# A change to a kernel

A Trainium2 kernel in Tile. Each change is traced through the code before it is run; then its result is given, and at the end why.

## The inputs

From the reference program:

~~~python
D_MODEL = 1024
BATCH = 1
SEQ = 512
DEPTH = 2
GRID_W = 64
CTX_LEN = 256
HEAD_DIM = 64
D_FF = 4 * D_MODEL
NORM_EPS = 1e-6
ROPE_BASE = 10000.0
NEG_INF = -1e30
GROUP_W = D_MODEL // 4
D_MIX = 4 * GROUP_W
NA_HEADS = GROUP_W // HEAD_DIM
WIN_H = 8
WIN_W = 16
NA_QBLK_W = 16
NA_KSPAN_W = 32
SWA_HEADS = GROUP_W // HEAD_DIM
SWA_KV_HEADS = 2
SWA_WINDOW = 128
SWA_BLOCK = 128
MLA_HEADS = 4
MLA_Q_LORA = 256
MLA_KV_LORA = 128
MLA_NOPE = 64
MLA_ROPE = 32
MLA_V = GROUP_W // MLA_HEADS
MLA_BLOCK = 128
SSD_INNER = GROUP_W
SSD_HEAD_DIM = 64
SSD_HEADS = SSD_INNER // SSD_HEAD_DIM
SSD_GROUPS = 2
SSD_STATE = 128
SSD_CONV = 5
SSD_CHUNK = 128
SSD_CONV_CH = SSD_INNER + 2 * SSD_GROUPS * SSD_STATE
NA_IN = 3 * NA_HEADS * HEAD_DIM
SWA_IN = (SWA_HEADS + 2 * SWA_KV_HEADS) * HEAD_DIM
MLA_IN = MLA_Q_LORA + MLA_KV_LORA + MLA_ROPE
SSD_IN = SSD_INNER + SSD_CONV_CH + 2 * SSD_HEADS
N_IN = NA_IN + SWA_IN + MLA_IN + SSD_IN
kernel_name = "hybrid_parallel_groups_dit_block"
~~~

The reference program's inputs, by name, type and shape:

~~~text
x: float32 [1, 512, 1024]
c: float32 [1, 1024]
ctx: float32 [1, 256, 1024]
c_ctx: float32 [1024]
w_mod: float32 [2, 1024, 6144]
b_mod: float32 [2, 6144]
g_norm1: float32 [2, 1024]
w_in: float32 [2, 1024, 2728]
na_rpb: float32 [2, 4, 15, 31]
swa_sink: float32 [2, 4]
mla_g_q: float32 [2, 256]
mla_g_kv: float32 [2, 128]
mla_w_uq: float32 [2, 256, 384]
mla_w_ukv: float32 [2, 128, 512]
ssd_conv_w: float32 [2, 5, 768]
ssd_conv_b: float32 [2, 768]
ssd_dt_bias: float32 [2, 2, 4]
ssd_a_log: float32 [2, 2, 4]
ssd_d: float32 [2, 4]
ssd_g_norm: float32 [2, 256]
w_out: float32 [2, 1024, 1024]
g_norm2: float32 [2, 1024]
w_mlp1: float32 [2, 1024, 4096]
w_mlp2: float32 [2, 4096, 1024]
g_final: float32 [1024]
~~~

## The kernel

This version passes the check below. Parts that the changes do not touch are left out, as marked.

~~~python
from contextlib import ExitStack, nullcontext
import concourse.bass as bass
import concourse.tile as tile
from concourse import mybir
from concourse._compat import with_exitstack
F32 = mybir.dt.float32
F32R = mybir.dt.float32r
I32 = mybir.dt.int32
AF = mybir.ActivationFunctionType
ALU = mybir.AluOpType
AX = mybir.AxisListType
P = 128
KD = 8
SEQ = 512
CTX = 256
T = SEQ + CTX
DEPTH = 2
EPS = 1e-6
BIG = 1e30
GW = 64
GH = 8
IN_BLOCKS = (
    [("xbc", i, 1952 + 128 * i) for i in range(6)]
    + [("z", i, 1696 + 128 * i) for i in range(2)]
    + [("cq", i, 1280 + 128 * i) for i in range(2)]
    + [("ckv", 0, 1536)]
    + [("sq", i, 768 + 128 * i) for i in range(2)]
    + [("sk", 0, 1024)]
    + [("nq", i, 128 * i) for i in range(2)]
    + [("nk", i, 256 + 128 * i) for i in range(2)]
)
BLK = {(g, i): n for n, (g, i, _) in enumerate(IN_BLOCKS)}
NB = 424
VEC = {}
_at = 0
for _n, _w in (("b_mod", 48), ("g1", 8), ("g2", 8), ("gf", 8), ("g_q", 2), ("g_kv", 1), ("conv_b", 6),
               ("conv_w", 30), ("ssd_g", 2), ("d_skip", 2), ("sink", 4), ("a_log", 8), ("dt_bias", 8)):
    VEC[_n] = (_at, _at + _w)
    _at += _w
NVEC = _at
MPROJ = 3
MLAG = (7, 1)
LOWU = (0, 0)
LOWD = (0, 0)
MV = (2, 1)
NU = 40
OS, OM, ON, OD = 0, 2, 4, 6
REUSE = 2
SUMS = 0
CTXQ = 0
AFTER = 1
WARM = 32
NAHEAD = (3, 5)
PACE = (6, 6, 6)
NRM = ((1, 1), (0, 0))
LATE = 0
SSDN = (11, 11)
OUTN = (13, 13)
MLAN = (0, 3)
PROJN = (6, 11)
CONVN = (11, 12)
BACK = (0, 1, 0, 2, 1, 2, 1, 1)
PVM = 1
SLAG = 0
SHARE = ((0.6, 0.8, 0.9), (0.6, 0.7, 0.8))
SR = (1, 1, 1)
QORD = (0, 1, 2)
QF = 1
NQ = 2
ECE = (1,)
WTE = 0
WAE = 0
PN = (1, 3)
RS = (0.723552284, -3.06928058, 2.75650997, -0.653713922, 0.893529892)
CON = {}
_at = 0
for _n, _w in (("ident", 128), ("sel", 2), ("up", 128), ("lo", 128), ("perm_s", 128), ("perm_m", 128),
               ("band", 384), ("krc", 128), ("krs", 128)):
    CON[_n] = (_at, _at + _w)
    _at += _w
NCON = _at
NFIRST = CON["sel"][1]
@with_exitstack
def kernel_body(ctx: ExitStack, tc: tile.TileContext, D: dict, out: bass.AP, dbg=None):
    nc = tc.nc
    V = nc.vector
    A = nc.scalar
    G = nc.gpsimd
    PE = nc.tensor
    counter = [0]
    def nm(s):
        counter[0] += 1
        return f"{s}_{counter[0]}"
    cp = ctx.enter_context(tc.tile_pool(name="cp", bufs=1))
    wp = ctx.enter_context(tc.tile_pool(name="wp", bufs=3))
    up = ctx.enter_context(tc.tile_pool(name="up", bufs=NU))
    kp = ctx.enter_context(tc.tile_pool(name="kp", bufs=1))
    sp = ctx.enter_context(tc.tile_pool(name="sp", bufs=2))
    ps_s = ctx.enter_context(tc.tile_pool(name="ps_s", bufs=4, space=bass.MemoryType.PSUM))
    ps_t = ctx.enter_context(tc.tile_pool(name="ps_t", bufs=4, space=bass.MemoryType.PSUM))
    def unit(tag, name, dtype=F32):
        if tag == "u":
            return up.tile([P, T], dtype, tag="u", name=name)
        return kp.tile([P, 776], dtype, tag=tag, name=name, bufs={"pr": 4, "pT": 3, "q": 4}[tag])
    def pss():
        return ps_s.tile([P, 512], F32, tag="s", name=nm("pS"))
    def pst():
        return ps_t.tile([P, 512], F32, tag="t", name=nm("pt"))
    con = cp.tile([P, NCON], F32, tag="con", name="con")
    G.dma_start(con[:, :NFIRST], D["con"][:, :NFIRST])
    cv = {k: con[:, a:b] for k, (a, b) in CON.items()}
    ident = cv["ident"]
    ones = cp.tile([P, P], F32, tag="ones", name="ones")
    V.memset(ones, 1.0)
    zero = cp.tile([P, 1], F32, tag="zero", name="zero")
    V.memset(zero, 0.0)
    vecs = []
    for l in range(DEPTH):
        t = cp.tile([P, NVEC], F32, tag=f"vec{l}", name=f"vec{l}")
        G.dma_start(t, D["vec"][l])
        vecs.append({k: t[:, a:b] for k, (a, b) in VEC.items()})
        vecs[l]["conv"] = t[:, VEC["conv_b"][0]:VEC["conv_w"][1]]
    craw = cp.tile([P, KD, 2], F32, tag="craw", name="craw")
    nc.sync.dma_start(craw, D["cT"])
    cact = cp.tile([P, KD, 32], F32, tag="cact", name="cact")
    V.memset(cact, 0.0)
    cth = cp.tile([P, KD, 2], F32, tag="cth", name="cth")
    A.activation(cth, craw, AF.Tanh, scale=0.5)
    V.tensor_scalar(craw, craw, 0.5, None, ALU.mult)
    V.scalar_tensor_tensor(cact[:, :, 0:2], cth, 1.0, craw, ALU.add, ALU.mult)
    mods = [cp.tile([P, 48, 2], F32, tag=f"mod{l}", name=f"mod{l}") for l in range(DEPTH)]
    gsc = [cp.tile([P, 2, KD, 2], F32, tag=f"gsc{l}", name=f"gsc{l}") for l in range(DEPTH)]
    def scales(l, i):
        g = gsc[l][:, i]
        V.tensor_scalar(g, mods[l][:, 8 + 24 * i:16 + 24 * i, :], 1.0, None, ALU.add)
        V.tensor_tensor(g, g, vecs[l][f"g{i + 1}"][:, :, None].to_broadcast([P, KD, 2]), ALU.mult)
    def mod_sums(l, b0=0):
        steps = []
        for at in range(b0, 48, 6):
            nb = min(6, 48 - at)
            box = []
            W = nb * P
            for k in range(KD):
                def step(at=at, W=W, k=k, box=box):
                    w = (wp.tile([P, T], F32, tag="wr", name=nm("wm")) if l else unit("u", nm("wm")))[:, :W]
                    nc.sync.dma_start(w, D["w_mod"][l, k * P:(k + 1) * P, at * P:at * P + W])
                    if k == 0:
                        box.extend(unit("pT" if l else "u", nm("ma"))[:, :W] for _ in range(2))
                    for i, a in enumerate(box):
                        if k == 0:
                            V.tensor_scalar(a, w, cact[:, k, i:i + 1], None, ALU.mult)
                        else:
                            V.scalar_tensor_tensor(a, w, cact[:, k, i:i + 1], a, ALU.mult, ALU.add)
                steps.append((len(steps), step))
            def total(W=W, box=box):
                ps, n = pst(), W // 2
                for g in range(4):
                    PE.matmul(ps[32 * g:32 * g + 32, 0:n], ones[:, 0:32],
                              box[g // 2][:, (g % 2) * n:(g % 2) * n + n], start=True, stop=True)
                box[:] = [unit("q", nm("msb"))]
                A.copy(box[0][:, 0:n], ps[:, 0:n])
            def turned(at=at, nt=nb // 2, box=box):
# ... lines 163 to 171 left out
                for i in range(2):
                    if at < 16 + 24 * i <= at + 2 * nt:
                        scales(l, i)
            late = MLAG[l]
            steps.append((len(steps) + late, total))
            steps.append((len(steps) + late + 3, turned))
        return [f for _, f in sorted(steps, key=lambda x: x[0])]
    def split_w(raw, shape, pool, th, tl, bufs=None, low=V):
        kw = {"bufs": bufs} if bufs else {}
        wh = pool.tile(shape, F32R, tag=th, name=nm(th), **kw)
        wl = pool.tile(shape, F32R, tag=tl, name=nm(tl), **kw)
        A.copy(wh, raw)
        low.tensor_tensor(wl, raw, wh.bitcast(F32), ALU.subtract)
        return wh, wl
    def load_w(src, nk, low=V):
        raw = wp.tile([P, nk, P], F32, tag="wr", name=nm("wr"))
        nc.sync.dma_start(raw, src)
        return split_w(raw, [P, nk, P], wp, "wh", "wl", low=low)
    def segs_of(full):
        return [(0, 0, SEQ), (1, SEQ, CTX)] if full else [(0, 0, SEQ)]
    def dense(src, acts, segs, evac, ks=range(KD), w=None, low=V):
        k0, nk = min(ks), max(ks) - min(ks) + 1
        wh, wl = w or load_w(src[:, k0:k0 + nk, :], nk, low)
        for s, c0, n in segs:
            ps = pst()
            mm = [(wh, 0, k) for k in ks] + [(wl, 0, k) for k in ks] + [(wh, 1, k) for k in ks]
            for i, (w, a, k) in enumerate(mm):
                PE.matmul(ps[:, :n], w[:, k - k0, :], acts[k][a][:, c0:c0 + n],
                          start=i == 0, stop=i == len(mm) - 1)
            evac(s, c0, n, ps[:, :n])
        return wh, wl
    def merge(*gens):
        gens = [[g, 0, n] for g, n in gens]
        while gens:
            g = min(gens, key=lambda x: (x[1] + 0.5) / x[2])
            try:
                next(g[0])
                g[1] += 1
            except StopIteration:
                gens.remove(g)
    def rsqrt_small(y, ss, n, tag):
        v = sp.tile([P, n], F32, tag=tag + "v", name=nm("rsv"))
        q = sp.tile([P, n], F32, tag=tag + "q", name=nm("rsq"))
        V.tensor_scalar(y.bitcast(I32), ss.bitcast(I32), -0.5, 1597463007.0, ALU.mult, ALU.add)
        V.scalar_tensor_tensor(v, y, RS[0], y, ALU.mult, ALU.mult)
        V.tensor_tensor(v, v, ss, ALU.mult)
        V.scalar_tensor_tensor(q, v, RS[1], v, ALU.add, ALU.mult)
        V.scalar_tensor_tensor(v, v, RS[3], v, ALU.add, ALU.mult)
        V.scalar_tensor_tensor(y, q, RS[2], y, ALU.add, ALU.mult)
        V.scalar_tensor_tensor(y, v, RS[4], y, ALU.add, ALU.mult)
    def rstd_col(sq, width, n_feat, bank=pst):
        nt = width // P
        pst_ = bank()
        for t in range(nt):
            for i, x in enumerate(sq):
                PE.matmul(pst_[:, t:t + 1], x[:, t * P:(t + 1) * P], ones[:, 0:1], start=i == 0,
                          stop=i == len(sq) - 1)
        ss = sp.tile([P, nt], F32, tag=f"ss{nt}", name=nm("ss"))
        V.tensor_scalar(ss, pst_[:, :nt], 1.0 / n_feat, EPS, ALU.mult, ALU.add)
        rs = sp.tile([P, nt], F32, tag=f"rs{nt}", name=nm("rs"))
        rsqrt_small(rs, ss, nt, f"r{nt}")
        return rs
    def bcast(rs, width, bank=pst):
        pb = bank()
        for t in range(width // P):
            PE.transpose(pb[:, t * P:(t + 1) * P], rs[:, t:t + 1].to_broadcast([P, P]), ident)
        return pb
    def norm_seg(h, c0, n, order, acts, gs=None, shift=None, r=0, scale=None, final=None):
        cs = slice(c0, c0 + n)
        sq = []
        for i, d in enumerate(order):
            q = unit("q", nm("sq"))
            A.activation(q[:, :n], h[d][:, cs], AF.Square)
            if scale is not None:
                A.activation(h[d][:, cs], h[d][:, cs], AF.Copy, scale=scale[:, d:d + 1])
            if 0 < i < KD - (LATE if scale is None else 2):
                G.tensor_tensor(sq[0][:, :n], sq[0][:, :n], q[:, :n], ALU.add)
            else:
                sq.append(q)
            yield
        rs = rstd_col(sq, n, 1024)
        yield
        pb = bcast(rs, n)
        yield
        if final is not None:
            for d in order:
                final(d, cs, pb[:, :n])
                yield
            return
        if not acts:
            acts.extend((unit("u", nm("ah"), F32R), unit("u", nm("al"), F32R)) for _ in range(KD))
        for d in range(KD):
            t = unit("pr", nm("xn"))
            V.scalar_tensor_tensor(t[:, :n], h[d][:, cs], gs[:, d, r:r + 1], pb[:, :n], ALU.mult, ALU.mult)
            ah, al = acts[d][0][:, cs], acts[d][1][:, cs]
            if d % PN[1] < PN[0]:
                A.activation(t[:, :n], t[:, :n], AF.Identity, bias=shift[:, d, r:r + 1])
                A.copy(ah, t[:, :n])
                G.tensor_tensor(al, t[:, :n], ah.bitcast(F32), ALU.subtract)
            else:
                A.activation(ah, t[:, :n], AF.Identity, bias=shift[:, d, r:r + 1])
                V.scalar_tensor_tensor(al, t[:, :n], shift[:, d, r:r + 1], ah.bitcast(F32), ALU.add, ALU.subtract)
            yield
    def split_o(o, pieces):
        ah, al = unit("u", nm("oh"), F32R), unit("u", nm("ol"), F32R)
        return (ah, al), [lambda cs=slice(c0, c0 + n): (
            A.copy(ah[:, cs], o[:, cs]),
            V.tensor_tensor(al[:, cs], o[:, cs], ah[:, cs].bitcast(F32), ALU.subtract)) for _, c0, n in pieces]
    def split_all(o, pieces):
        parts, steps = split_o(o, pieces)
        for f in steps:
            f()
        return parts
    def dump(name, a):
        if dbg is not None and name in dbg:
            nc.sync.dma_start(dbg[name], a)
    turn = [0.0, 0.74]
    def evac(dst, src):
        turn[0] += turn[1]
        if turn[0] >= 1.0:
            turn[0] -= 1.0
            A.copy(dst, src)
        else:
            V.tensor_copy(dst, src)
    anchors = []
    LAG = 2
    def behind(fn, lag=LAG):
        if len(anchors) >= lag:
            with tc.issue_after(anchors[-lag]):
                fn()
        else:
            fn()
    def attend(q, k, parts, sinks, vt, put, sgn=-1.0, paired=False):
        tabs = len(parts) > 1
        nkt = sum(n for _, n, _ in parts) // P
        probs = []
        m2 = sp.tile([P, 2], F32, tag="m2", name=nm("m2"), bufs=4)
        s2 = sp.tile([P, 2], F32, tag="s2", name=nm("s2"), bufs=4)
        def terms(a):
            if not isinstance(q[a], tuple):
                return [(q[a], k[a])]
            return [(q[a][0], k[a][0]), (q[a][1], k[a][0]), (q[a][0], k[a][1])]
        ats = ([], [])
        if paired:
            off, prev = 0, None
            for k0, n, tab in parts:
                if off == 0 or off + n - b0 > 512:
                    banks, b0 = (pss(), pss()), off
                dst = [banks[a][:, off - b0:off - b0 + n] for a in range(2)]
                nmm = len(terms(0))
                for i in range(nmm):
                    for a in range(2):
                        x, y = terms(a)[i]
                        with (tc.issue_after(prev.ins) if prev else nullcontext()):
                            prev = PE.matmul(dst[a], x, y[:, k0:k0 + n], start=i == 0, stop=i == nmm - 1)
                for a in range(2):
                    ats[a].append((dst[a], off, n, tab))
                off += n
        else:
            for a in range(2):
                off = 0
                for k0, n, tab in parts:
                    if off == 0 or off + n - b0 > 512:
                        bank, b0 = pss(), off
                    dst = bank[:, off - b0:off - b0 + n]
                    mm = terms(a)
                    for i, (x, y) in enumerate(mm):
                        PE.matmul(dst, x, y[:, k0:k0 + n], start=i == 0, stop=i == len(mm) - 1)
                    ats[a].append((dst, off, n, tab))
                    off += n
        for a in range(2):
            pr = unit("pr", nm("pr"))
            at = ats[a]
            mcol = m2[:, a:a + 1]
            if tabs:
                first = BIG if sinks is None else sinks[a]
                for i, (ps, o0, n, tab) in enumerate(reversed(at)):
                    V.tensor_tensor_reduce(pr[:, o0:o0 + n], ps,
                                           zero.to_broadcast([P, n]) if tab is None else tab[a], -sgn,
                                           first if i == 0 else m2x, ALU.add, ALU.min,
                                           mcol if i == len(at) - 1 else (m2x := sp.tile([P, 1], F32, tag="m2x", name=nm("mx"), bufs=4)))
                src = pr[:, :off]
            else:
                ps = at[0][0]
                if sgn < 0:
                    V.tensor_reduce(mcol, ps[:, :off], AX.X, ALU.min)
                else:
                    V.tensor_reduce(mcol, ps[:, :off], AX.X, ALU.max, negate=True)
                if sinks is not None:
                    V.tensor_tensor(mcol, mcol, sinks[a], ALU.min)
                src = ps[:, :off]
            A.activation(pr[:, :off], src, AF.Exp, scale=-1.0 if tabs else sgn, bias=mcol, accum_out=s2[:, a:a + 1])
            if sinks is not None:
                e1 = sp.tile([P, 1], F32, tag="e1", name=nm("e1"), bufs=4)
                A.activation(e1, sinks[a], AF.Exp, scale=-1.0, bias=mcol)
                V.tensor_tensor(s2[:, a:a + 1], s2[:, a:a + 1], e1, ALU.add)
            V.reciprocal(s2[:, a:a + 1], s2[:, a:a + 1])
            if NRM[(not tabs) + 0][a]:
                V.tensor_scalar(pr[:, :off], pr[:, :off], s2[:, a:a + 1], None, ALU.mult)
            else:
                A.activation(pr[:, :off], pr[:, :off], AF.Copy, scale=s2[:, a:a + 1])
            probs.append(pr)
        pts = []
        for a in range(2):
            pT = unit("pT", nm("pT"))
            for g0 in range(0, nkt, 4):
                n = min(4, nkt - g0)
                pt = pst()
                for i in range(n):
                    PE.transpose(pt[:, i * P:(i + 1) * P], probs[a][:, (g0 + i) * P:(g0 + i + 1) * P], ident)
                evac(pT[:, g0 * P:(g0 + n) * P], pt[:, :n * P])
            pts.append(pT)
        pv = pt[:, 384:512] if PVM and nkt % 4 else pst()
        for t in range(nkt):
            for a in range(2):
                last_mm = PE.matmul(pv[64 * a:64 * a + 64, :P], vt(a, t), pts[a][:, t * P:(t + 1) * P],
                                    start=t == 0, stop=t == nkt - 1)
        anchors.append(last_mm.ins)
        put(pv[:, :P])
    dp = ctx.enter_context(tc.tile_pool(name="dp", bufs=1, space=bass.MemoryType.DRAM))
    h = []
    for d in range(KD):
        t = unit("u", nm("h"))
        (nc.sync, nc.scalar)[d % 2].dma_start(t[:, :SEQ], D["hT"][d * P:(d + 1) * P, :SEQ])
        h.append(t)
    todo = mod_sums(0, 16)
    def more(n=1):
        for _ in range(n):
            if todo:
                todo.pop(0)()
    hold_src = [D["hT"][d * P:(d + 1) * P, :] for d in range(KD)]
    acts = []
    oscr = [dp.tile([KD, P, 2, KD, P], F32, tag=f"oscr{l}", name=nm("oscr")) for l in range(DEPTH)]
    def split_ahead(l):
        if l:
            def block(d):
                for i, x in enumerate(load_w(D["w_out"][l, d], KD)):
                    G.dma_start(oscr[l][d, :, i], x.bitcast(F32))
            return [lambda d=d: block(d) for d in range(KD)]
        due = []
        def spill():
            if due:
                d, ks, parts = due.pop()
                for i, x in enumerate(parts):
                    G.dma_start(oscr[l][d, :, i, ks], x.bitcast(F32))
        def half(d, ks):
            spill()
            raw, wh, wl = (unit("u", nm(n), t)[:, 0:512].rearrange("p (k c) -> p k c", c=P)
                           for n, t in (("or", F32), ("oh", F32R), ("ol", F32R)))
            nc.sync.dma_start(raw, D["w_out"][l, d, :, ks])
            A.copy(wh, raw)
            V.tensor_tensor(wl, raw, wh.bitcast(F32), ALU.subtract)
            due.append((d, ks, (wh, wl)))
        return [lambda d=d, k=k: half(d, slice(k, k + 4)) for d in range(KD) for k in (0, 4)] + [spill]
    fetched = [0]
    def fetch_o(l, d, k0, nk):
        fetched[0] += 1
        w = wp.tile([P, 2, nk, P], F32R, tag=("wr", "wh", "wl")[fetched[0] % 3], name=nm("wo"))
        nc.sync.dma_start(w.bitcast(F32), oscr[l][d, :, :, k0:k0 + nk, :])
        return w[:, 0], w[:, 1]
    def first_mod(d):
        ps = pst()
        for k in range(KD):
            if k % 3 == 0:
                w = unit("u", nm("wm"))
                nk = min(3, KD - k)
                nc.sync.dma_start(w[:, :nk * 256], D["w_mod0"][d, :, k:k + nk, :].rearrange("p k c -> p (k c)"))
            g = k % 4
            PE.matmul(ps[32 * g:32 * g + 32, 0:256], cact[:, k, :], w[:, (k % 3) * 256:(k % 3) * 256 + 256],
                      start=k < 4, stop=k >= 4)
        m = unit("q", nm("msb"))
        A.copy(m[:, 0:256], ps[:, 0:256])
        yield
        pt = ps[:, 256:260]
        for i in range(2):
            PE.matmul(pt[:, 2 * i:2 * i + 2], m[:, i * P:(i + 1) * P], cv["sel"], start=True, stop=True)
        mv = mods[0][:, 0:16, :].rearrange("p (i d) r -> p i d r", i=2)[:, :, d, :]
        b = vecs[0]["b_mod"][:, 0:16].rearrange("p (i d) -> p i d", i=2)[:, :, d]
        V.tensor_tensor(mv, pt.rearrange("p (i r) -> p i r", i=2), b[:, :, None].to_broadcast([P, 2, 2]), ALU.add)
        V.tensor_scalar(gsc[0][:, 0, d, :], mods[0][:, 8 + d, :], 1.0, vecs[0]["g1"][:, d:d + 1], ALU.add, ALU.mult)
        yield
    def first_norm(load_b, lat, ctx_):
        pbs = unit("u", nm("pbs"))
        gs, shift = gsc[0][:, 0], mods[0][:, 0:8, :]
        def squares(c0, n, tag):
            acc, late = None, []
            for d in range(KD):
                q = unit(tag, nm("sq"))
                A.activation(q[:, :n], h[d][:, c0:c0 + n], AF.Square)
                if acc is None:
                    acc = q
                elif d < KD - SUMS:
                    V.tensor_tensor(acc[:, :n], acc[:, :n], q[:, :n], ALU.add)
                else:
                    late.append(q)
            return [acc, *late]
        def modulate(d, s, c0, n):
            cs = slice(c0, c0 + n)
            t = unit("pr", nm("xn"))
            V.scalar_tensor_tensor(t[:, :n], h[d][:, cs], gs[:, d, s:s + 1], pbs[:, cs], ALU.mult, ALU.mult)
            A.activation(acts[d][0][:, cs], t[:, :n], AF.Identity, bias=shift[:, d, s:s + 1])
            V.scalar_tensor_tensor(acts[d][1][:, cs], t[:, :n], shift[:, d, s:s + 1],
                                   acts[d][0][:, cs].bitcast(F32), ALU.add, ALU.subtract)
        pw = pst()
        for i in range(WARM):
            PE.matmul(pw[:, :P], ones, ones, start=True, stop=True)
        rs = rstd_col(squares(0, SEQ, "q"), SEQ, 1024)
        fm = [first_mod(d) for d in range(KD)]
        next(fm[0])
        load_b(0)
        pb = bcast(rs, SEQ)
        A.copy(pbs[:, 0:SEQ], pb)
        next(fm[0])
        acts.extend((unit("u", nm("ah"), F32R), unit("u", nm("al"), F32R)) for _ in range(KD))
        modulate(0, 0, 0, SEQ)
        next(fm[1])
        next(fm[1])
        for i in range(KD):
            nc.sync.dma_start(h[i][:, SEQ:T], D["hT"][i * P:(i + 1) * P, SEQ:T])
        modulate(1, 0, 0, SEQ)
        for d in range(KD):
            if d < AFTER:
                lat(d)
            if d + 2 < KD:
                next(fm[d + 2])
                if d % 2 == 0:
                    load_b(d // 2 + 1)
            if d == 4:
                nc.sync.dma_start(con[:, NFIRST:], D["con"][:, NFIRST:])
            if d == CTXQ:
                sq = squares(SEQ, CTX, "pr")
            if d >= AFTER:
                lat(d)
            if d + 2 < KD:
                next(fm[d + 2])
                modulate(d + 2, 0, 0, SEQ)
            if d == CTXQ + 1:
                rs = rstd_col(sq, CTX, 1024)
            if d == CTXQ + 2:
                pb = bcast(rs, CTX)
                V.tensor_copy(pbs[:, SEQ:T], pb[:, :CTX])
                modulate(0, 1, SEQ, CTX)
            if d > CTXQ + 2:
                modulate(d - CTXQ - 2, 1, SEQ, CTX)
                ctx_(d - CTXQ - 3)
        for d in range(KD - CTXQ - 2, KD):
            modulate(d, 1, SEQ, CTX)
            ctx_(d - 1)
        ctx_(KD - 1)
    order = ExitStack()
    order.enter_context(tc.manual_schedule(engines={nc.sync.engine, nc.tensor.engine}))
    def transition(block, norm, parts):
        w, before = {}, iter(())
        for pi, part in enumerate(parts):
            order = range(KD) if pi % 2 == 0 else range(KD - 1, -1, -1)
            now = norm(*part, order)
            for i, d in enumerate(order):
                w[d] = block(d, part, w[d] if pi and i < REUSE else None)
                for _ in range(BACK[i]):
                    next(before, None)
                if i:
                    next(now)
            for _ in before:
# ... lines 535 to 538 left out
    for l in range(DEPTH):
        last = l == DEPTH - 1
        vec = vecs[l]
        full = segs_of(True)
        segs = segs_of(not last)
        parts = [(0, 0, 256), (0, 256, 256)] if last else full
        fine = parts if last else [(0, 0, 256), (0, 256, 256), (1, SEQ, CTX)]
        WS = sum(n for _, _, n in segs)
# ... lines 547 to 550 left out
        dk = kp.tile([P, 6, 40], F32, tag="dk", name=nm("dk"), bufs=1)
        def vtok(t, c0, n):
            return vs[0][:, t * P + c0:t * P + c0 + n]
        acc = [pss()[:, :NB] for _ in range(4)]
        slabs = []
        def slab(pc, tiles, kks=range(2)):
            for kk in kks:
                k = 2 * pc + kk
                for t in tiles:
                    for x, (a, w) in enumerate(((0, 0), (0, 1), (1, 0))):
                        PE.matmul(acc[t], acts[k][a][:, t * P:(t + 1) * P], slabs[pc][w][:, kk, :],
                                  start=k == 0 and x == 0, stop=k == KD - 1 and x == 2)
        def load_b(pc):
            raw = wp.tile([P, 2, NB], F32, tag="wr", name=nm("br"))
            nc.sync.dma_start(raw, D["w_b"][l, pc])
            slabs.append(split_w(raw, [P, 2, NB], wp, "wh", "wl"))
        if l == 0:
            def ctx_(k):
                if k == 0:
                    acc.extend(pst()[:, :NB] for _ in range(2))
                slab(k // 2, (4, 5), [k % 2])
# ... lines 572 to 589 left out
        vscr = dp.tile([T, 256], F32, tag=f"vscr{l}", name=nm("vscr"))
# ... lines 591 to 598 left out
        def in_proj(g, i, sg, fn):
            dense(D["w_a"][l, BLK[g, i]], acts, sg, fn)
            more(MPROJ)
        def copy_to(tile_, scale=None, permute=False):
            def fn(s, c0, n, ps):
                dst = tile_[:, c0:c0 + n]
                src = ps
                if permute and s == 0:
                    dst = tile_[:, 0:SEQ].rearrange("p (c r) -> p r c", r=GH)
                    src = ps.rearrange("p (r c) -> p r c", c=GW)
                if scale is None:
                    evac(dst, src)
                else:
                    A.activation(dst, src, AF.Copy, scale=scale)
            return fn
        def split_to(hi, lo, scale):
            def fn(s, c0, n, ps):
                dst, low = hi[:, c0:c0 + n], lo[:, c0:c0 + n]
                src = ps
                if s == 0:
                    dst, low = (x[:, 0:SEQ].rearrange("p (c r) -> p r c", r=GH) for x in (hi, lo))
                    src = ps.rearrange("p (r c) -> p r c", c=GW)
                A.activation(dst, src, AF.Copy, scale=scale)
                V.scalar_tensor_tensor(low, src, scale, dst.bitcast(F32), ALU.mult, ALU.subtract)
            return fn
        def proj(g, i):
            if SR[1] and g == "nk":
                blocks[g, i] = unit("u", nm(g), F32R), unit("u", nm(g), F32R)
                in_proj(g, i, full, split_to(*blocks[g, i], 1.0))
                return
            blocks[g, i] = unit("u", nm(g))
            in_proj(g, i, segs if g in ("cq", "sq", "nq") else full,
                    copy_to(blocks[g, i], scale={"sq": -0.125, "nq": 0.125}.get(g), permute=g in ("nq", "nk")))
        def small(name):
            return kp.tile([P, 6, 8], F32, tag=name, name=nm(name))
# ... lines 634 to 636 left out
        def time_steps():
# ... lines 638 to 651 left out
            ea = sp.tile([P, 8], F32, tag="ea", name=nm("ea"))
# ... lines 653 to 666 left out
        hconv = sp.tile([P, 36], F32, tag="hconv", name=nm("hconv"))
        V.tensor_scalar(hconv, vec["conv"], 0.5, None, ALU.mult)
        def conv(i):
            sg = full if i < 4 else segs
            W = sum(n for _, _, n in sg)
            raw = unit("q", nm("raw"))
            for c0, n in ((0, 2), (514, 4), (774, 2)):
                G.memset(raw[:, c0:c0 + n], 0.0)
            def put(s, c0, n, ps):
                evac(raw[:, 2 + 4 * s + c0:2 + 4 * s + c0 + n], ps)
            in_proj("xbc", i, sg, put)
            wc = hconv[:, 6:36].rearrange("p (k i) -> p k i", i=6)[:, :, i]
            n = W + 4 * (len(sg) - 1)
            acc = unit("q", nm("acc"))
            A.activation(acc[:, :n], raw[:, 0:n], AF.Identity, scale=wc[:, 0:1], bias=hconv[:, i:i + 1])
            for kk in range(1, 5):
                V.scalar_tensor_tensor(acc[:, :n], raw[:, kk:kk + n], wc[:, kk:kk + 1], acc[:, :n],
                                       ALU.mult, ALU.add)
            A.activation(raw[:, :n], acc[:, :n], AF.Tanh)
            xt_ = unit("u", nm("xbcT"))
            for s, c0, m in sg:
                V.scalar_tensor_tensor(xt_[:, c0:c0 + m], raw[:, c0 + 4 * s:c0 + 4 * s + m], 1.0,
                                       acc[:, c0 + 4 * s:c0 + 4 * s + m], ALU.add, ALU.mult)
            xbcT[i] = xt_
        zs = {}
        def gate_z(i):
            z = unit("u", nm("z"))
            th = unit("q", nm("zt"))
            def put(s, c0, n, ps):
                A.activation(th[:, c0:c0 + n], ps, AF.Tanh, scale=0.5)
                A.activation(z[:, c0:c0 + n], ps, AF.Copy, scale=0.5)
            in_proj("z", i, segs, put)
            V.scalar_tensor_tensor(z[:, :WS], th[:, :WS], 1.0, z[:, :WS], ALU.add, ALU.mult)
            zs[i] = z
        def ssd():
# ... lines 702 to 705 left out
            def piece():
                if not box:
                    su = unit("u", nm("st"))
                    box.extend(su[:, 256 * i:256 * i + 256] for i in range(3))
                return box.pop(0)
            def st(t, g, di, e):
                return S[t, g][:, (2 * di + e) * 64:(2 * di + e) * 64 + 64]
# ... lines 713 to 728 left out
            def state(t, bk, xw):
                pn = pst()
                for g in range(2):
                    PE.matmul(pn[:, g * 256:(g + 1) * 256], bk[:, g * P:(g + 1) * P],
                              xw[:, g].rearrange("p d e f -> p (d e f)"), start=True, stop=True)
                for g in range(2):
                    S[t, g] = piece()
                    evac(S[t, g], pn[:, g * 256:(g + 1) * 256])
            ahead = []
            for t in order_f:
                ahead.append((t, *load(t)))
                if len(ahead) > SLAG:
                    state(*ahead.pop(0))
                yield
# ... lines 743 to 758 left out
            for t in range(WS // P):
                cs = slice(t * P, (t + 1) * P)
                for g in range(2):
                    pc, pb = pss(), pss()
                    BT, CT = xbcT[2 + g], xbcT[4 + g]
# ... lines 764 to 787 left out
                    for i, en in enumerate(ECE):
                        n = 4 // len(ECE)
                        (G, V)[en].tensor_tensor(ec[:, i * n:i * n + n], ec[:, i * n:i * n + n],
                                                 CT[:, None, cs].to_broadcast([P, n, P]), ALU.mult)
                    py = pst()
                    for e in range(2):
# ... lines 794 to 798 left out
                        for i, (a, b) in enumerate(mm):
                            PE.matmul(py[64 * e:64 * e + 64, :P], a, b, start=i == 0, stop=i == len(mm) - 1)
                    y = kp.tile([P, P], F32, tag="y", name=nm("y"), bufs=2)
                    V.scalar_tensor_tensor(y, xbcT[g][:, cs], vec["d_skip"][:, g:g + 1], py[:, :P], ALU.mult, ALU.add)
# ... lines 803 to 821 left out
        def rows(x, a, cs=slice(0, T)):
            if isinstance(x, tuple):
                return tuple(y[64 * a:64 * a + 64, cs] for y in x)
            return x[64 * a:64 * a + 64, cs]
        def split_q(x, n):
            hi, lo = (sp.tile([P, P], F32R, tag=g, name=nm(g), bufs=NQ) for g in ("nqh", "nql"))
            A.copy(hi[0:n], x)
            G.tensor_tensor(lo[0:n], x, hi[0:n].bitcast(F32), ALU.subtract)
            return hi, lo
        def mla():
# ... lines 832 to 861 left out
            krr = kp.tile([P, 6, 32], F32, tag="krr", name=nm("krr"))
            tk = kp.tile([P, 4, 32], F32, tag="tk", name=nm("tk"))
# ... lines 864 to 874 left out
            def put_k(hd, r0, r1, c0, n, ps):
                if not SR[2]:
                    evac(kh[hd][r0:r1, c0:c0 + n], ps)
                    return
                hi, lo = (x[r0:r1, c0:c0 + n] for x in kh[hd])
                A.copy(hi, ps)
                V.tensor_tensor(lo, ps, hi.bitcast(F32), ALU.subtract)
# ... lines 882 to 927 left out
            yield
            if not QF:
                yield from queries()
            for b in range(2):
                om = unit("u", nm("om"))
                for j in range(WS // P):
                    cs = slice(j * P, (j + 1) * P)
                    part = [(0, SEQ, None), (SEQ, CTX, None)] if j < 4 else [(SEQ, CTX, None)]
                    def vt(a, t, b=b, j=j):
                        t, hd = t if j < 4 else 4 + t, 2 * b + a
                        return vm[t // 3][:, (t % 3) * 256 + hd * 64:(t % 3) * 256 + hd * 64 + 64]
                    qs = [qh[2 * b + a][0:96, cs] for a in range(2)]
                    ks = [kh[2 * b + a] for a in range(2)]
                    if SR[2]:
                        qs = [tuple(x[0:96] for x in split_q(x, 96)) for x in qs]
                        ks = [tuple(x[0:96] for x in y) for y in ks]
                    else:
                        ks = [x[0:96] for x in ks]
                    attend(qs, ks,
                           part, None, vt, lambda ps, om=om, cs=cs: evac(om[:, cs], ps))
                    yield
                dump(f"om{l}{b}", om[:, :WS])
                oacts[OM + b] = split_all(om, segs)
        def swa_rope():
# ... lines 952 to 954 left out
            for key in (("sq", 0), ("sq", 1), ("sk", 0)):
# ... lines 956 to 961 left out
                V.tensor_tensor(x[:, :SEQ], x[:, :SEQ], t[:, :SEQ], ALU.add)
                if SR[0] and key[0] == "sk":
                    blocks[key] = split_all(x, full)
                yield
        def swa():
            nsink = sp.tile([P, 4], F32, tag="nsink", name=nm("nsink"))
            V.tensor_scalar(nsink, vec["sink"], -1.0, None, ALU.mult)
            for b in range(2):
                os_ = unit("u", nm("os"))
                for j in range(WS // P):
                    cs = slice(j * P, (j + 1) * P)
                    lo_, hi_ = max(j - 1, 0), min(j + 1, 3)
                    nb = (hi_ - lo_ + 1) * P
                    if j < 4:
                        m0 = (lo_ - (j - 1)) * P
                        tab = cv["band"][:, m0:m0 + nb]
                        part = [(lo_ * P, nb, [tab, tab]), (SEQ, CTX, None)]
                        tiles = list(range(lo_, hi_ + 1)) + [4, 5]
                    else:
                        part, tiles = [(SEQ, CTX, None)], [4, 5]
                    def vt(a, t, tiles=tiles):
                        return vtok(tiles[t], 64 * a, 64)
                    x = blocks["sq", b][:, cs]
                    if SR[0]:
                        x = split_q(x, P)
                    attend([rows(x, a, slice(0, P)) for a in range(2)], [rows(blocks["sk", 0], a) for a in range(2)], part,
                           [nsink[:, hd:hd + 1] for hd in (b, b + 2)], vt,
                           lambda ps, os_=os_, cs=cs: evac(os_[:, cs], ps), paired=True)
                    yield
                dump(f"ob{l}{b}", os_[:, :WS])
                oacts[OS + b] = split_all(os_, segs)
        vnu = []
        def vnap(j, c0, n):
            if not vnu:
                vnu.extend(unit("u", nm("vnap")) for _ in range(3))
                cols = vscr[0:SEQ, :].rearrange("(r c) f -> c r f", c=GW)
                for i, c0_ in enumerate((0, 16, 32, 48, 8, 24, 40)):
                    G.dma_start(vnap(i, 0, 256), cols[c0_:c0_ + 16])
                for i in range(2):
                    G.dma_start(vnap(7 + i, 0, 256), vscr[SEQ + i * P:SEQ + (i + 1) * P, :])
            return vnu[j // 3][:, (j % 3) * 256 + c0:(j % 3) * 256 + c0 + n]
        tabs = {}
        def na_tables(b):
            for i in range(2):
                tt = unit("u", nm("tab"))
                nc.sync.dma_start(tt, D["na_tab"][l, b, :, i * T:(i + 1) * T])
                tabs[b, i] = tt
                yield
        def na():
            for b in range(2):
                on = unit("u", nm("on"))
                for j in range(WS // P):
                    cs = slice(j * P, (j + 1) * P)
                    if j < 4:
                        tt = [2 * (1, 0, 0, 2)[j] + a for a in range(2)]
                        tt = [tabs[b, i // 3][:, (i % 3) * 256:(i % 3) * 256 + 256] for i in tt]
                        part, tiles = [((0, 64, 192, 256)[j], 256, tt), (SEQ, CTX, None)], [*(
                            (0, 1), (4, 5), (5, 6), (2, 3))[j], 7, 8]
                    else:
                        part, tiles = [(SEQ, CTX, None)], [7, 8]
                    def vt(a, t, b=b, tiles=tiles):
                        c0 = (2 * b + a) * 64
                        return vnap(tiles[t], c0, 64)
                    x = blocks["nq", b][:, cs]
                    if SR[1]:
                        x = split_q(x, P)
                    def put(ps, on=on, j=j, cs=cs):
                        if j < 4:
                            dst = on[:, 0:SEQ].rearrange("p (r c) -> p c r", c=GW)[:, 16 * j:16 * j + 16, :]
                            evac(dst, ps.rearrange("p (c r) -> p c r", r=GH))
                        else:
                            evac(on[:, cs], ps)
                    attend([rows(x, a, slice(0, P)) for a in range(2)], [rows(blocks["nk", b], a) for a in range(2)], part, None, vt, put, sgn=1.0, paired=True)
                    if j == 3:
                        oacts[ON + b], steps = split_o(on, segs)
                    if j in (3, 5):
                        steps.pop(0)()
                    yield
                dump(f"oa{l}{b}", on[:, :WS])
        def calls(*fns):
            for f in fns:
                behind(f)
                yield
        KA, KB = (0, 1, 2, 3), (4, 5, 6, 7)
        h = [None] * KD
        hold = hold_src
        def out_block(d, part, s, c0, n, ks, w=None):
            if h[d] is None:
                h[d] = unit("u", nm("h"))
            src = h[d][:, c0:c0 + n]
            if part == 0:
                old = unit("pT", nm("old"))
                nc.sync.dma_start(old[:, :n], hold[d][:, c0:c0 + n])
                src = old[:, :n]
            def add(s, c0, n, ps):
                V.scalar_tensor_tensor(h[d][:, c0:c0 + n], ps, mod[:, 16 + d, s:s + 1], src, ALU.mult, ALU.add)
            return dense(None, oacts, [(s, c0, n)], add, ks, w or fetch_o(l, d, min(ks), len(ks)))
        def pj(*keys):
            return [lambda k=k: proj(*k) for k in keys]
        na_ = 2 * WS // P
        turn[1] = SHARE[l][0]
        latent = mla()
        proj("ckv", 0)
        proj("cq", 0)
        next(latent)
        proj("cq", 1)
        next(latent)
        next(latent)
        time_steps()
        proj("sq", 0)
        next(latent)
        rope = [lambda: next(roped) for _ in range(3)]
        roped = swa_rope()
        merge((latent, MLAN[l] + na_),
              (calls(*pj(("sq", 1), ("sk", 0)), *rope, *pj(("nq", 0), ("nk", 0), ("nq", 1), ("nk", 1))), PROJN[l]))
        turn[1] = SHARE[l][1]
        merge((swa(), na_),
              (calls(*[lambda i=i: conv(i) for i in range(6)], lambda: gate_z(0), lambda: gate_z(1)), CONVN[l]),
              (calls(*(split_ahead(0) if l == 0 else [])), 17))
        more(len(todo))
        for b in range(2):
            for _ in na_tables(b):
                pass
        vnap(0, 0, 64)
        turn[1] = SHARE[l][2]
        outa = [lambda d=d, p=p: out_block(d, 0, *p, KA) for p in parts for d in range(KD)]
        merge((ssd(), SSDN[l] + na_), (na(), na_), (calls(*outa), OUTN[l]))
        nacts = []
        def norm2(s, c0, n, order):
            return norm_seg(h, c0, n, order, nacts, gsc[l][:, 1], mod[:, 24:32, :], s)
        rest = transition(lambda d, p, w: out_block(d, 1, *p, KB, w), norm2, fine)
        if not last:
            hscr = dp.tile([KD * P, SEQ], F32, tag="hscr", name=nm("hscr"))
            hold_src = [hscr[d * P:(d + 1) * P, :] for d in range(KD)]
        def up_block(qd, f, sg, out=None, w=None):
            hh, hl = out or (unit("u", nm("hh"), F32R), unit("pT" if f == KD - 1 else "u", nm("hl"), F32R))
            def act(s, c0, n, ps):
                r, r2 = unit("q", nm("r")), unit("pr", nm("r2"))
                A.activation(r[:, :n], ps, AF.Relu)
                A.activation(hh[:, c0:c0 + n], r[:, :n], AF.Square)
                V.tensor_tensor(r2[:, :n], r[:, :n], r[:, :n], ALU.mult)
                V.tensor_tensor(hl[:, c0:c0 + n], r2[:, :n], hh[:, c0:c0 + n].bitcast(F32), ALU.subtract)
            w = dense(D["w_mlp1"][l, qd * KD + f], nacts, sg, act, w=w, low=(V, G)[LOWU[l]])
            return (hh, hl), w
        def down_block(qd, d, hid, sg, w=None):
            def add(s, c0, n, ps):
                V.scalar_tensor_tensor(h[d][:, c0:c0 + n], ps, mod[:, 40 + d, s:s + 1], h[d][:, c0:c0 + n],
                                       ALU.mult, ALU.add)
            w = dense(D["w_mlp2"][l, qd, d], hid, sg, add, w=w, low=(V, G)[LOWD[l]])
            if qd == 3 and not last and sg[0][0] == 0:
                cs = slice(sg[0][1], sg[0][1] + sg[0][2])
                nc.scalar.dma_start(hold_src[d][:, cs], h[d][:, cs])
            return w
        if not last:
            sums, ahead = mod_sums(l + 1), split_ahead(l + 1)
            for i, f in enumerate(sums):
                todo.append(f)
                if i % 8 == 7 and ahead:
                    todo.append(ahead.pop(0))
            todo.extend(ahead)
        for qd in range(4):
            hid = []
            if qd == 0:
                ahead = []
                for f in range(NAHEAD[l]):
                    ahead.append(up_block(qd, f, parts[:1]))
                    for _ in range(PACE[l]):
                        next(rest, None)
                for _ in rest:
                    pass
                for f, (o, w) in enumerate(ahead):
                    hid.append(up_block(qd, f, parts[1:], o, w if len(ahead) < 3 else None)[0])
            while len(hid) < KD:
                hid.append(up_block(qd, len(hid), segs)[0])
                more(MV[0])
            if qd < 3:
                for d in range(KD):
                    down_block(qd, d, hid, segs)
                    more(MV[1])
        more(len(todo))
        acts = []
        if last:
            def final(d, cs, pb):
                V.tensor_tensor(h[d][:, cs], h[d][:, cs], pb, ALU.mult)
                (nc.sync, nc.scalar)[d % 2].dma_start(out[d * P:(d + 1) * P, cs], h[d][:, cs])
            def norm1(s, c0, n, order):
                return norm_seg(h, c0, n, order, None, scale=vec["gf"], final=final)
        else:
            def norm1(s, c0, n, order):
                return norm_seg(h, c0, n, order, acts, gsc[l + 1][:, 0], mods[l + 1][:, 0:8, :], s)
        rest = transition(lambda d, p, w: down_block(3, d, hid, [p], w), norm1, fine)
    for _ in rest:
        pass
def _layout(inp):
    import numpy as np
    f = np.float32
    c_ = np.ascontiguousarray
    g = {k: np.asarray(v) for k, v in inp.items()}
    D = {}
    D["hT"] = c_(np.concatenate([g["x"][0].T, g["ctx"][0].T], axis=1))
    cc = np.stack([g["c"][0], g["c_ctx"]], axis=1)
    D["cT"] = c_(cc.reshape(KD, P, 2).transpose(1, 0, 2))
    D["w_mod"] = c_(g["w_mod"])
    wm = g["w_mod"][0][:, 0:2048].reshape(KD, P, 2, KD, P)
    D["w_mod0"] = c_(wm.transpose(3, 1, 0, 2, 4).reshape(KD, P, KD, 256))
    w_in = g["w_in"]
    sq = np.concatenate([np.arange(768 + 64 * h, 768 + 64 * h + 64) for h in (0, 2, 1, 3)])
    cols = []
    for n, i, c0 in IN_BLOCKS:
        cols.append(sq[128 * i:128 * i + 128] if n == "sq" else np.arange(c0, c0 + 128))
    wa = w_in[:, :, np.concatenate(cols)].reshape(DEPTH, KD, P, len(IN_BLOCKS), P)
    D["w_a"] = c_(wa.transpose(0, 3, 2, 1, 4))
    bc = np.concatenate([np.arange(512, 768), np.arange(1152, 1280), np.arange(2720, 2728), np.arange(1664, 1696)])
    wb = w_in[:, :, bc].reshape(DEPTH, 4, 2, P, NB)
    D["w_b"] = c_(wb.transpose(0, 1, 3, 2, 4))
    uq = np.concatenate([np.arange(96 * h, 96 * h + 64) for h in range(4)] +
                        [np.arange(96 * h + 64, 96 * h + 96) for h in range(4)])
    D["w_uq"] = c_(g["mla_w_uq"][:, :, uq].reshape(DEPTH, 2, P, 384).transpose(0, 2, 1, 3))
    ukv = np.concatenate([np.arange(128 * h, 128 * h + 64) for h in range(4)] +
                         [np.arange(128 * h + 64, 128 * h + 128) for h in range(4)])
    D["w_ukv"] = c_(g["mla_w_ukv"][:, :, ukv])
    rows = np.concatenate([np.arange(256 + 64 * h, 256 + 64 * h + 64) for h in (0, 2, 1, 3)] +
                          [np.arange(512, 768), np.arange(0, 256), np.arange(768, 1024)])
    wo = g["w_out"][:, rows, :].reshape(DEPTH, KD, P, KD, P)
    D["w_out"] = c_(wo.transpose(0, 3, 2, 1, 4))
    D["w_mlp1"] = c_(g["w_mlp1"].reshape(DEPTH, KD, P, 32, P).transpose(0, 3, 2, 1, 4))
    D["w_mlp2"] = c_(g["w_mlp2"].reshape(DEPTH, 4, KD, P, KD, P).transpose(0, 1, 4, 3, 2, 5))
    vec = np.zeros((DEPTH, P, NVEC), f)
    def put(l, name, a):
        lo, hi = VEC[name]
        vec[l, :, lo:hi] = a
    for l in range(DEPTH):
        put(l, "b_mod", g["b_mod"][l].reshape(48, P).T)
        put(l, "g1", g["g_norm1"][l].reshape(KD, P).T)
        put(l, "g2", g["g_norm2"][l].reshape(KD, P).T)
        put(l, "gf", g["g_final"].reshape(KD, P).T)
        put(l, "g_q", g["mla_g_q"][l].reshape(2, P).T)
        put(l, "g_kv", g["mla_g_kv"][l].reshape(1, P).T)
        put(l, "conv_b", g["ssd_conv_b"][l].reshape(6, P).T)
        put(l, "conv_w", g["ssd_conv_w"][l].reshape(30, P).T)
        put(l, "ssd_g", g["ssd_g_norm"][l].reshape(2, P).T)
        put(l, "d_skip", np.repeat(g["ssd_d"][l], 64).reshape(2, P).T)
# ... lines 1204 to 1208 left out
    def cput(name, a):
        lo, hi = CON[name]
        con[:, lo:hi] = a
# ... lines 1212 to 1222 left out
    def rope(dim):
        nf = dim // 4
        inv = (1.0 / (f(10000.0) ** (np.arange(nf, dtype=f) / f(nf)))).astype(f)
        tok = np.arange(SEQ)
        pos = np.stack([(tok // GW).astype(f), (tok % GW).astype(f)])
        d = np.arange(dim)
        half, w = d // (dim // 2), d % (dim // 2)
        ang = pos[half].astype(f) * inv[w % nf][:, None]
        return np.cos(ang).astype(f), (np.sin(ang) * np.where(w < nf, -1, 1)[:, None]).astype(f)
    c, s = rope(64)
    D["rope_s"] = c_(np.stack([np.tile(c, (2, 1)), np.tile(s, (2, 1))], axis=1))
    c, s = rope(32)
    D["rope_m"] = c_(np.stack([np.tile(c, (4, 1)), np.tile(s, (4, 1))], axis=1))
# ... lines 1236 to 1250 left out
def kernel(**inputs):
# ... lines 1252 to 1257 left out
    D = {k: nc.dram_tensor(f"in_{k}_dram", a.shape, F32, kind="ExternalInput").ap() for k, a in arrays.items()}
    out = nc.dram_tensor("out_0_dram", (1024, SEQ), F32, kind="ExternalOutput").ap()
# ... lines 1260 to 1264 left out
~~~

## The check

Each version is built for the chip and then run in the instruction-level simulator with its race detector on. The run must end, and the outputs must be finite and agree with the reference within bounds. A version can fail by a data race, a semaphore race, a deadlock, NaN or inf, wrong values, a read of memory that it has not written, or a refusal by the build. The simulator fills memory that was never written with NaN and refuses most reads of bytes that still belong to an earlier tile. Tile gives a tile its slot at its first write; tiles of one tag take their slots in the order in which the code first writes them, while other ready work may be reordered; a deadlock over slots is found when the kernel is built. The race detector takes semaphore waits and drains, with what follows from them, as order. Queue order serves between TensorE's matmuls and transposes, except in the row-tile case below; on another engine it does not order a compute instruction's write after an earlier compute instruction's read, whatever the distance. It also counts as data races, when nothing orders them, two engines on one PSUM bank and 32-partition quadrant, reads included; two matmuls from different row tiles of one tiling mode into one bank and quadrant; and two Pool instructions in which different Q7 cores both read or both write the same 16 partitions, the cores being counted from each operand's start partition. A wait on an engine's compute instruction covers its earlier compute instructions. Most reads of SBUF or PSUM bytes last written under another tensor's name are refused, padding included.

## Change 1, to the kernel above

~~~diff
--- before.py
+++ after.py
@@ -39,7 +39,7 @@
     _at += _w
 NVEC = _at
 MPROJ = 3
-MLAG = (7, 1)
+MLAG = (10, 1)
 LOWU = (0, 0)
 LOWD = (0, 0)
 MV = (2, 1)
@@ -1078,14 +1078,14 @@
         merge((swa(), na_),
               (calls(*[lambda i=i: conv(i) for i in range(6)], lambda: gate_z(0), lambda: gate_z(1)), CONVN[l]),
               (calls(*(split_ahead(0) if l == 0 else [])), 17))
-        more(len(todo))
         for b in range(2):
             for _ in na_tables(b):
                 pass
         vnap(0, 0, 64)
         turn[1] = SHARE[l][2]
         outa = [lambda d=d, p=p: out_block(d, 0, *p, KA) for p in parts for d in range(KD)]
-        merge((ssd(), SSDN[l] + na_), (na(), na_), (calls(*outa), OUTN[l]))
+        merge((ssd(), SSDN[l] + na_), (na(), na_), (calls(*outa), OUTN[l]),
+              (calls(*[more] * len(todo)), 20))
         nacts = []
         def norm2(s, c0, n, order):
             return norm_seg(h, c0, n, order, nacts, gsc[l][:, 1], mod[:, 24:32, :], s)
~~~

### Trace

1. The hunks.
 - `MLAG = (10, 1)`: layer 0 sort keys of `total` and `turned` move 3 later. Touches "u" boxes, the "q" tile `msb` and "t" banks.
 - `more(len(todo))` goes from before `na_tables`.
 - `merge(...)` gains `(calls(*[more] * len(todo)), 20)`, so leftover modulation steps run among `ssd`, `na` and `out_block`. Touches "u", "q", "t", `mods[0]`, the sync queue.

2. The list. `mod_sums(0, 16)` has blocks at 16, 22, 28, 34, 40, 46, each of 8 steps, `total` and `turned`: 60 entries. Block 0 has steps 0–7, `total` at 8+10=18, `turned` at 9+13=22. Block 1 has steps 10–17, then 28 and 32. The last has steps 50–57, then 68 and 72. Does any `total` precede its sums? No: key 18 follows 7, and 68 follows 57. `turned` follows its `total` in every block, so `box[:] = [...]` is set before it is read.

3. Boxes. At lag 7, box 0 was read at key 15, after block 1 took its pair at 10. Now it is read at 18, still before block 2 takes a pair at 20. At most two pairs live either way, but the overlap lasts through steps 15–17.

4. What is left over? The printed calls to `in_proj` are 18, each `more(MPROJ)`, so 54 entries; 6 remain if hidden code calls none. The tail in key order is 50, 51, `turned` of block 3 (52), 52–57, `total` 4 (58), `turned` 4 (62), `total` 5 (68), `turned` 5 (72). The six are steps 56 and 57, then the two `total`/`turned` pairs. Boxes 4 and 5, four "u" tiles, now live into the last merge.

5. Are modulation values read early? `out_block` reads `mod[:, 16 + d, ...]`, columns 16–23, from blocks 0 and 1, whose `turned` keys are 22 and 32, popped well inside the first 54. `scales(0, 1)` fires where `at < 40 <= at + 6`, at=34, key 52, also popped. Columns 40–47 are read by `down_block` after the merge. `merge` runs each generator to StopIteration, so `todo` is empty before `norm2`. The closing line is `gens.remove(g)` only on exhaustion.

6. Do 40 "u" slots suffice in the merge? Visible live tiles at its start: `oacts` 8, `xbcT` 6, `zs` 2, `nq` 2, `nk` 4, tables 4, `vnap` 3 = 29; with boxes 33. Merge keys: `ssd` (i+.5)/23, `na` /12, `outa` /13, `more` /20.
 - .022 state t0, first `st` tile: 34. .025 step 56, `wm` briefly 35. .038 h0: 35. .042 `on`: 36.
 - .065 second `st`: 37. .075 step 57: 38, back to 37. .115 h1: 38.
 - .125 `na` j=1, then `total` 4 reads box 4: 36.
 - .152 third `st`: 37. .192 h2: 38. .196 fourth `st`: 39.
 - .225 `total` 5 frees box 5. After that the layout is as before the change.
 The visible peak up to `total` 5 is 39. Hidden `ssd` and `load` may use "u" as well, and a shortage could be a deadlock. It stays possible, not shown. In the earlier merges hidden `mla` tiles prevent a sum.

7. "q" has 4 slots. `msb` is taken by `A.copy(box[0]...)` at .125 and read by `turned` at .175; the second spans .225 to .275. One slot at a time is held. The printed `na` and `out_block` use "pr" and "pT". In phase 2, `conv` holds `raw` and `acc`, so three with `msb`. Hidden users of "q" in `ssd` are not visible.

8. PSUM. `total` writes four 32-partition column tiles of one fresh "t" bank with 128-row operands; row tiling does not differ, and `A.copy` follows as a tracked reader. By the Trainium skill's PSUM page `start=True` clears the bank on the written quadrants only; each group is a single matmul, so nothing accumulated is lost.

9. Ordering edges. `behind(more)` adds edges from anchors two back, already traced on TensorE, so the manual order agrees and no cycle arises. Semaphores are generated from accesses, and no bare wait is removed. For l=1 `todo` is empty and `calls()` ends at once.

10. Forecast. Values and order close on the printed lines. The riskiest access is step 56's `wm` write with two boxes live; the visible count stays within 39 up to `total` 5, which frees its pair at .225. The residual risk is a slot deadlock through hidden "u" tiles. A pass is expected.

Verdict before the run: it passes the check (chance of passing: 70 in 100).

### Result

The version deadlocked.

~~~text
DeadlockException: Deadlock detected!
Tile pt_808_3717 (needed by I-3718, InstMatmult from kernel.py::199) is waiting for a slot of tag 't' of pool 'ps_t' (bufs=4); all of that tag's slots are held by pt_763_3523, pt_772_3549, pt_773_3576, pt_799_3687.
Tile pr_865_3959 (needed by I-3962, InstActivation from kernel.py::363) is waiting for a slot of tag 'pr' of pool 'kp' (bufs=4); all of that tag's slots are held by pr_821_3806, pr_824_3816, pr_842_3885, pr_845_3895.
Tile pS_901_4077 (needed by I-4078, InstMatmult from kernel.py::717) is waiting for a slot of tag 's' of pool 'ps_s' (bufs=4); all of that tag's slots are held by pS_863_3951, pS_864_3952, pS_880_4006, pS_881_4007.
Tile nqh_968_4351 (needed by I-4353, InstTensorCopy from kernel.py::828) is waiting for a slot of tag 'nqh' of pool 'sp' (bufs=2); all of that tag's slots are held by nqh_911_4117, nqh_938_4229.
Tile ol_743_3458 (needed by I-3461, InstTensorTensor from kernel.py::423) is waiting for a slot of tag 'u' of pool 'up' (bufs=40); all of that tag's slots are held by ah_40_232, ah_42_234, ah_44_236, ah_46_238, ah_48_240, ah_50_242, ah_52_244, ah_54_246, al_41_233, al_43_235, al_45_237, al_47_239, al_49_241, al_51_243, al_53_245, al_55_247, ma_643_2987, ma_644_2988, ma_737_3440, ma_738_3441, nk_459_2112, nk_460_2113, nk_529_2427, nk_530_2428, nq_410_1889, nq_503_2304, oh_387_1807, oh_527_2421, oh_742_3457, ol_388_1808, ol_528_2422, or_741_3456, os_545_2513, vs_132_675, xbcT_573_2659, xbcT_607_ [cut]
If the tiles on a line above must be live at the same time, raise bufs= for their tag or give some of them another tag.
  line 1260, in kernel: with _tile.TileContext(nc, schedule_with_timeline_sim=True) as tc:
~~~

## Trying a fix

Tag 'u' is full in the second merge, before the new calls. Its line names 36 holders before the cut: 16 acts and pairs ma_643/644 and ma_737/738 among them; the four cut ones are likely the other xbcT. In sorted order, lag 10 puts `turned` 3 (key 52) behind step 50, so step 50 becomes pop 48, in `conv(5)`, instead of 49, in `gate_z(0)`. Block 5's pair thus precedes ol_743, and the second `os` waits behind it; likely that keeps the pt banks and pt_808, the matmul before the acts can go. `MLAG` set it off. Step 50 must return to pop 49: at lag 8 `turned` 3 has key 50 and sorts first, while 9 is too late. NU=41 would lack one of the two slots.

~~~diff
--- before.py
+++ after.py
@@ -40,5 +40,5 @@
 NVEC = _at
 MPROJ = 3
-MLAG = (10, 1)
+MLAG = (8, 1)
 LOWU = (0, 0)
 LOWD = (0, 0)
~~~

Without block 5's pair, 38 holders remain: `ol` makes 39, `or` leaves, the two OS parts make 40, and the old `os` makes room for the new one. The six pops left are `total` 4, steps 56 and 57, `turned` 4, `total` 5 and `turned` 5. Up to `total` 5 the last merge still peaks at 39 visible "u" tiles, at .196. Hidden `ssd` tiles could exceed that, or a shifted bank order could stall; otherwise it should pass. Chance of passing: 77 in 100.

The patched version passed the check.

The run confirms that lag 8 clears the deadlock, though not on a chip; it does not confirm the likely bank chain. The pop numbers assume that left-out lines do not call `more`, and the tile sums that they hold no "u" tile there beyond those in the report. Nor is it shown that `NU=41` would lack a slot: that sum keeps the parts of the stuck `half` live, but the next `spill` reads only those parts, is not held by `behind`, which binds work on TensorE alone, and may free them in time. The patch cures the fault for the check without added order. It keeps the spread of the six leftover steps but gives up two of the three keys of extra lag; lag 7 would also restore pop 49, untested.

## Why change 1 failed

The deciding rule is the check's: tiles of one tag are first written in code order, so one blocked "u" tile holds back every later one, even where its own work is ready. Before the change `turned` 3 had key 49 and sorted ahead of step 50. Block 5's pair then came after the second `os`, and by the report's holders the demand up to that `os` reaches exactly 40.

On a chip. The build stops while the instructions are being ordered, so no program exists and nothing reaches a chip.

The trace in hindsight. Step 6 missed it: it summed only the last merge and dismissed the rest with "In the earlier merges hidden `mla` tiles prevent a sum". `latent` is exhausted in the first merge, and in the second the 16 `acts` tiles are still held while each `half` adds three "u" tiles.

Step 3 asked only when a pair is released. The lag also moves `turned` 3 across step 50, which makes the next pair one pop earlier; "At most two pairs live either way" did not settle the space.

Step 4 had the sorted tail, with step 50 ahead of `turned` 3, but used it only for the last merge. That `total` 4 falls after the 54 pops was not decisive: in the patched version it is pop 55, still after them, and that passes.

Step 9 relied on the manual order, yet the report shows "s" tiles coded after I-3718 already held while it waits. The risk that steps 6 and 10 named, a "u" deadlock, was the right kind in the wrong merge; the write that step 10 called riskiest, step 56's `wm`, was not the one that blocked.

To carry over. When a lag moves entries of a sorted work list, recount the pops and the tag's live tiles in every merge the list crosses: an entry sorted later also brings the next one forward, and with it a first write that may block all later tiles of that tag.
